# A change to a kernel

A Trainium2 kernel in raw Bass. Each change is traced through the code before it is run; then its result is given, and at the end why.

## The inputs

From the reference program:

~~~python
D_MODEL = 1024
BATCH = 1
SEQ = 256
DEPTH = 2
GRID_W = 64
CTX_LEN = 256
CHUNK = 64
SHORT_CONV = 3
GLA_HEADS = 4
GLA_DK = 128
GLA_DV = 256
GLA_GATE_RANK = 16
GLA_GATE_TAU = 16.0
SSD_HEADS = 16
SSD_HEADDIM = 64
SSD_STATE = 128
SSD_GROUPS = 2
DT_MIN = 0.001
DT_MAX = 0.1
CONF_CH = D_MODEL
CONF_KERNEL = 31
GDN_HEADS = 8
GDN_DK = 128
GDN_DV = 128
N_EXPERTS = 16
EC_CAPACITY = 2
EXPERT_FF = D_MODEL
GLA_QK = GLA_HEADS * GLA_DK
GLA_V = GLA_HEADS * GLA_DV
SSD_INNER = SSD_HEADS * SSD_HEADDIM
SSD_BC = SSD_GROUPS * SSD_STATE
GDN_QK = GDN_HEADS * GDN_DK
GDN_V = GDN_HEADS * GDN_DV
AB_SPLITS = (GLA_QK, GLA_QK, GLA_V, GLA_V, 2 * GLA_GATE_RANK, SSD_INNER, SSD_INNER, SSD_BC, SSD_BC, 2 * SSD_HEADS)
IN_AB = 2 * GLA_QK + 2 * GLA_V + 2 * GLA_GATE_RANK + 2 * SSD_INNER + 2 * SSD_BC + 2 * SSD_HEADS
AB_MIX = GLA_V + SSD_INNER
CD_SPLITS = (CONF_CH, CONF_CH, GDN_QK, GDN_QK, GDN_V, GDN_V, 2 * GDN_HEADS, 2 * GDN_HEADS)
CD_MIX = CONF_CH + GDN_V
~~~

The reference program's inputs, by name, type and shape:

~~~text
x: float32 [1, 256, 1024]
c: float32 [1, 1024]
ctx: float32 [1, 256, 1024]
c_ctx: float32 [1024]
mod_w: float32 [2, 1024, 6144]
mod_b: float32 [2, 6144]
norm1_g: float32 [2, 1024]
norm2_g: float32 [2, 1024]
ab_w_in: float32 [1, 1024, 5696]
ab_b_in: float32 [1, 5696]
ab_w_out: float32 [1, 2048, 1024]
ab_b_out: float32 [1, 1024]
gla_w_gate2: float32 [1, 2, 16, 512]
gla_b_gate2: float32 [1, 2, 512]
gla_norm_g: float32 [1, 1024]
ssd_conv_w: float32 [1, 3, 1536]
ssd_conv_b: float32 [1, 1536]
ssd_dt_bias: float32 [1, 2, 16]
ssd_a_log: float32 [1, 2, 16]
ssd_d: float32 [1, 16]
ssd_norm_g: float32 [1, 1024]
cd_w_in: float32 [1, 1024, 6176]
cd_b_in: float32 [1, 6176]
cd_w_out: float32 [1, 2048, 1024]
cd_b_out: float32 [1, 1024]
conf_dw_w: float32 [1, 31, 1024]
conf_dw_b: float32 [1, 1024]
conf_ln_g: float32 [1, 1024]
conf_ln_b: float32 [1, 1024]
gdn_conv_w: float32 [1, 3, 3072]
gdn_a_log: float32 [1, 2, 8]
gdn_dt_bias: float32 [1, 2, 8]
gdn_norm_g: float32 [1, 1024]
moe_router: float32 [2, 1024, 16]
moe_w1: float32 [2, 16, 1024, 1024]
moe_w3: float32 [2, 16, 1024, 1024]
moe_w2: float32 [2, 16, 1024, 1024]
final_norm_g: float32 [1024]
~~~

## The kernel

This version passes the check below. Parts that the changes do not touch are left out, as marked.

~~~python
from contextlib import ExitStack
import concourse.bass as bass
from concourse import mybir
ALU = mybir.AluOpType
ACT = mybir.ActivationFunctionType
F32 = mybir.dt.float32
I32 = mybir.dt.int32
BF16 = mybir.dt.bfloat16
AX = mybir.AxisListType
P = 128
D = 1024
KD = D // P
SEQ = 256
T = 2 * SEQ
NT = T // P
CH = 64
NC = T // CH
GH, GDV = 4, 256
# ... lines 19 to 35 left out
AB_GLA = [("small", 0)] + [("q", i) for i in range(4)] + [("k", i) for i in range(4)] \
    + [("v", i) for i in range(8)] + [("r", i) for i in range(8)]
AB_SSD = [("xs", i) for i in range(8)] + [("bm", 0), ("bm", 1), ("cm", 0), ("cm", 1)] + [("z", i) for i in range(8)]
# ... lines 39 to 65 left out
        self.first, self.at, self.landed = {}, {}, []
# ... lines 67 to 72 left out
def hybrid_backbone(nc, A, out):
    rg = Ring()
    with ExitStack() as ctx:
        def sem(name):
            return ctx.enter_context(nc.semaphore(name))
        def sb(name, shape, dt=F32, stack=ctx):
            return stack.enter_context(nc.sbuf_tensor(name, shape, dt))
        bank01 = ctx.enter_context(nc.psum_tensor("bank01", [P, 2, 512], F32))
        bank23 = ctx.enter_context(nc.psum_tensor("bank23", [P, 2, 512], F32))
        ps = [bank01[:, 0, :], bank01[:, 1, :], bank23[:, 0, :], bank23[:, 1, :]] \
# ... lines 83 to 106 left out
        with ExitStack() as st:
            mixA = sb("mixA", [P, 8, T], F32, st)
            with ExitStack() as s2:
                g_q = sb("g_q", [P, GH, T], F32, s2)
                g_k = sb("g_k", [P, GH, T], F32, s2)
                g_v = sb("g_v", [P, 8, NT, P], F32, s2)
                gcum = sb("gcum", [P, 8, T], F32, s2)
                ex = rstd
                e1 = sb("e1", [P, T], F32, s2)
                e3 = sb("e3", [P, T], F32, s2)
                qg = sb("qg", [P, T], F32, s2)
                attm = sb("attm", [P, 2, NT, P], F32, s2)
# ... lines 119 to 127 stand in the diff
            with ExitStack() as s2:
                zmix = sb("zmix", [P, 8, T], F32, s2)
                xs_t = sb("xs_t", [P, 8, NT, P], F32, s2)
                bmc = sb("bmc", [P, 2, T], F32, s2)
                cmc = sb("cmc", [P, 2, T], F32, s2)
                bm_t = sb("bm_t", [P, 2, NT, P], F32, s2)
                cpad = x[:, 0:3, :].rearrange("p a b -> p (a b)")[:, 0:4 * (SEQ + 2)].rearrange("p (a b c) -> p a b c", a=2, b=2)
                cacc = x[:, 4:6, :]
                s_in = sb("s_in", [P, 3, T], F32, s2)
                row1 = sb("row1", [P, T], F32, s2)
                sqb = sb("sqb", [P, T], F32, s2)
                dtT, acT, dtw, cdec, eal, albuf, nacT = [sb(f"ssd_g{i}", [P, NT, 64], F32, s2) for i in range(7)]
# ... lines 140 to 223 left out
        def sg(name):
            if name not in S:
                S[name] = sem(name)
            return S[name]
# ... lines 228 to 262 left out
        GLA_KINDS = {"small": ("plain", False, True), "q": ("plain", False, True), "k": ("plain", False, True),
                     "v": ("plain", True, True), "r": ("silu", False, True)}
        SSD_KINDS = {"z": ("silu", False, True), "xs": ("conv", True, True), "bm": ("conv", True, True),
# ... lines 266 to 281 left out
        PLAN = {"gla": plan("gla", AB_GLA, GLA_KINDS, "ab_b", 0), "ssd": plan("ssd", AB_SSD, SSD_KINDS, "ab_b", len(AB_GLA)),
# ... lines 283 to 293 left out
        counts_ssd = 1 + max(p["turn"] for p in PLAN["ssd"] if p["turn"] is not None)
        conv_turn = [p["turn"] for made in PLAN.values() for p in made if p["conv"] is not None]
        SSD_ITEMS = [(g, d, i) for g in range(2) for i in range(3) for d in range(2)]
        SSD_KV = {z: v for v, z in enumerate([-4, -2, 0, 2, 4, 6, 13, 15, 17, 19, 21, 23])}
        SSD_ACC = {z: v for v, z in enumerate([-2, 0, 2, 4, 6, 8, 16, 17, 19, 21, 23, 25])}
        SSD_EVAC = {9: [0], 10: [1], 12: [2], 16: [3], 26: [4], 27: [5], 28: [6], 32: [7]}
        def ssd_order(d, i):
            return (1, 0, 3, 2)[i] if d else i
        def heads(ap):
            return ap.rearrange("p (c a b) -> p c a b", a=2, b=64)
        def edge(d):
            return P - 1 if d == 0 else 0
        def used(layer, q, gi):
            return rg.first[f"moe{layer}"] + 12 * q + gi + 1
# ... lines 308 to 333 left out
        def _(pe):
# ... lines 335 to 337 left out
            def modulation_rows(layer, r):
                first = rg.first[f"mod{layer}{r}"]
                if layer == 0 and r == 0:
                    pe.wait_ge(sg("cond_ready"), 1)
                else:
                    pe.wait_ge(sg("mod_row_copied"), 3 * layer + r)
                for kh in range(2):
                    group_in(first + kh)
                    w = slot(first + kh).rearrange("p g (k n) -> p g k n", k=4)
                    for k in range(4):
                        for g in range(4):
                            last = mm(ps[6][32 * g:32 * g + 32, :], act_c[:, 4 * kh + k, :], w[:, g, k, :],
                                      start=(kh == 0 and k == 0), stop=(kh == 1 and k == 3),
                                      tile_position=(0, 32 * g))
                    last.then_inc(w_used, 1)
                pe.drain().then_inc(sg("mod_rows"), 1)
            def modulation_turn(layer, r):
                pe.wait_ge(sg("mod_row_copied"), 3 * layer + r + 1)
                if layer == 0 and r == 0:
                    pe.wait_ge(sg("norm_ms"), 1)
                else:
                    pe.wait_ge(sg("mod_added"), 3 * layer + r)
                    if r == 0:
                        pe.wait_ge(sg("norm_ms"), 2)
                for q in range(4):
                    nc.tensor.transpose(ps[7][:, q * P:(q + 1) * P], mrow[:, q * P:(q + 1) * P], ident[:, :])
                pe.drain().then_inc(sg("mod_turned"), 1)
            def modulation(layer, r):
                modulation_rows(layer, r)
                modulation_turn(layer, r)
# ... lines 368 to 385 left out
            def gla_gate(n):
                h, d = n // 2, n % 2
                if n == 0:
                    pe.wait_ge(consts_in, 64)
                    pe.wait_ge(sg("proj_evacuated"), 1)
                if n >= 2:
                    pe.wait_ge(sg("gla_z"), n - 1)
                mm(ps[6 + n % 2][:, :], w2p[:, 4 * d + h, :], small[:, :], start=True, stop=True).then_inc(sg("gla_gz"), 1)
            def project(made, lag=2, gates=None, ready=None, between=None):
                for j in range(len(made) + lag):
                    if between is not None:
                        between(j)
                    if j < len(made):
# ... lines 399 to 401 left out
                        if p["no"] >= 4:
                            pe.wait_ge(sg("proj_evacuated"), p["no"] - 3)
# ... lines 404 to 406 left out
                                pe.wait_ge(sg("h_ready"), ready + k + 1)
                            last = mm(ps[p["no"] % 4][:, p["c0"]:T], w[:, k, :], hT[:, k, p["c0"]:T],
                                      start=(k == 0), stop=(k == KD - 1))
# ... lines 410 to 417 stand in the diff
                        pe.wait_ge(sg("turn_ready"), m + 1)
                        if m >= 2:
                            pe.wait_ge(sg("turn_copied"), m - 1)
                        src = turn_source(p)
                        for t in range(p["c0"] // P, NT):
                            last = nc.tensor.transpose(ps[4 + m % 2][:, t * P:(t + 1) * P], src[:, t * P:(t + 1) * P], ident[:, :])
                        last.then_inc(sg("turn_done"), 1)
            def gla():
                def turn_and_match(n, d):
                    pe.wait_ge(sg("gla_gated"), n + 1)
                    for t in range(NT):
                        nc.tensor.transpose(ps[0][:, t * P:(t + 1) * P], K1[d][:, t * P:(t + 1) * P], ident[:, :])
                    for t in range(NT):
                        tt = slice(t * P, (t + 1) * P)
                        last = mm(ps[1][:, tt], K0[d][:, tt], QG[d][:, tt], start=True, stop=True, skip_group_check=True)
                    last.then_inc(sg("gla_att"), 1)
                def direction(h, d, more):
# ... lines 435 to 443 stand in the diff
                        pe.wait_ge(sg("gla_saved"), h)
                    for t in range(NT):
                        mm(ps[6 + t // 2][:, 256 * (t % 2):256 * (t % 2) + 256], attm[:, d, t, :],
                           g_v[:, bass.ds(2 * h, 2), t, :], start=(d == 0 and t % 2 == 0), stop=False, skip_group_check=True)
# ... lines 448 to 450 left out
                    for c in range(NC):
                        if c == (0 if d == 0 else 3):
                            continue
                        b = 64 * (c % 2)
                        last = mm(ps[6 + c // 4][b:b + 64, 256 * (c // 2 % 2):256 * (c // 2 % 2) + 256],
                                  QG[d][:, 64 * c:64 * c + 64], sS[:, c, :], start=False, stop=True, skip_group_check=True,
# ... lines 457 to 467 stand in the diff
                        pe.wait_ge(sg("head_mixed"), h - 1)
                    for e in range(2):
                        for t in range(NT):
                            src = (g_q if t < 2 else g_k)[:, h, (t % 2) * 256 + e * P:(t % 2) * 256 + e * P + P]
                            last = nc.tensor.transpose(ps[2 * (h % 2) + e][:, t * P:(t + 1) * P], src, ident[:, :])
                    last.then_inc(sg("head_turned"), 1)
            def ssd_gates():
# ... lines 475 to 482 left out
                pe.wait_ge(sg("proj_evacuated"), len(PLAN["gla"]) + len(PLAN["ssd"]))
# ... lines 484 to 487 left out
            def ssd():
# ... lines 489 to 526 left out
                def outputs(k, q):
# ... lines 528 to 533 left out
                    for n in range(3 * q, 3 * q + 3):
# ... lines 535 to 537 left out
                        for hp in range(2):
                            half = slice(64 * hp, 64 * hp + 64)
                            right = mats[(4 * k + 2 * hp + kind - 1) % 8][:, tiles[t]] if kind else dskI[:, 2 * k + hp, :]
                            last = mm(ps[k % 4][half, tiles[t]], xs_t[:, k, t, half], right, start=False, stop=True,
                                      skip_group_check=True, tile_position=(0, 64 * hp))
# ... lines 543 to 563 left out
            def gdn_gates():
                pe.wait_ge(sg("gate_cums"), 2)
                pe.wait_ge(sg("proj_evacuated"), sum(len(made) for made in PLAN.values()))
# ... lines 567 to 570 left out
            def gdn():
# ... lines 572 to 576 left out
                def level_r(p, l):
# ... lines 578 to 581 left out
                    for d in range(2):
                        for t in range(NT):
                            if l < 6:
                                for hf in ((0, 1), (1, 0))[d]:
                                    r = half[hf]
                                    last = mm(U4[r, d ^ hf, t, :], S[r, d, t, r], H[r, d ^ hf, t, :], start=True, stop=True,
                                              skip_group_check=True, tile_position=(64 * hf, 64 * hf))
                            else:
                                to, of = half[d], half[1 - d]
                                last = mm(U4[to, d, t, :], S[of, d, t, to], H[of, 1, t, :], start=True, stop=True,
                                          skip_group_check=True, tile_position=(64 - 64 * d, 64 * d))
                    last.then_inc(sg("gdn_R"), 1)
                def level_p(p, l):
# ... lines 595 to 602 left out
                    for d in range(2):
                        for t in range(NT):
                            if l < 6:
                                for hf in ((0, 1), (1, 0))[d]:
                                    r, v = half[hf], d ^ hf
                                    last = mm(P4[r, v, t, :], H[r, v, t, :], Rs[r, v, t, :], start=True, stop=True,
                                              skip_group_check=True, tile_position=(64 * hf, 64 * hf))
                            else:
                                r = half[d]
                                last = mm(P4[r, d, t, :], H[r, 0, t, :], Rs[r, d, t, :], start=True, stop=True,
                                          skip_group_check=True, tile_position=(64 * d, 64 * d))
# ... lines 614 to 865 left out
            def experts(layer, streams):
# ... lines 867 to 882 left out
                def product(q, gi, kh, lhs, banks):
# ... lines 884 to 886 left out
                    for k in range(4):
# ... lines 888 to 893 left out
                        for s in streams:
                            for j in range(4):
                                last = mm(ps[banks + s][32 * j:32 * j + 32, :], lhs[s][:, 4 * kh + k, 32 * j:32 * j + 32],
                                          w[:, 4 * k + j, :], start=(kh == 0 and k == 0), stop=(kh == 1 and k == 3),
                                          tile_position=(0, 32 * j))
# ... lines 899 to 986 left out
            pe.wait_ge(consts_made, 1)
            norm(T)
# ... lines 989 to 997 stand in the diff
            ssd()
            out_projection_ab()
            modulation_rows(1, 0)
            route(0, (0, 1))
            experts(0, (0, 1))
            project(PLAN["cd"], ready=2 * KD, between=modulation_between)
# ... lines 1004 to 1009 left out
        def _(act):
# ... lines 1011 to 1014 left out
            def modulation(layer, r):
                act.wait_ge(sg("mod_rows"), 3 * layer + r + 1)
                if 3 * layer + r:
                    act.wait_ge(sg("mod_turned"), 3 * layer + r)
                act.drain()
                A_(mrow[:, :], ps[6][:, :], ACT.Copy).then_inc(sg("mod_row_copied"), 1)
            def norm(i, layer, which, cw):
                if i == 0:
                    act.wait_ge(consts_in, 48)
                    for k in range(KD // 2):
                        A_(hT[:, k, T - cw:T], x[:, k, T - cw:T], ACT.Square).then_inc(sg("norm_squares"), 1)
                act.wait_ge(sg("norm_ms"), i + 1)
                A_(rstd[:, T - cw:T], rstd[:, T - cw:T], ACT.Sqrt).then_inc(sg("norm_root"), 1)
                if i == 0:
                    modulation(0, 0)
# ... lines 1030 to 1032 left out
                for k in range(KD):
                    act.wait_ge(sg("norm_scaled"), 8 * i + k + 1)
                    for s in range(2):
                        if s == 0 and cw < T:
                            continue
                        cc = slice(s * SEQ, (s + 1) * SEQ)
# ... lines 1039 to 1044 stand in the diff
                A_(gz, ps[6 + n % 2][:, :], ACT.Identity, bias=col("gla_bg", 4 * d + h)).then_inc(sg("gla_z"), 1)
            def gla_softplus(n):
                act.wait_ge(sg("gla_absz"), n + 1)
                A_(gu, gu, ACT.Exp, scale=-1.0)
                if n:
                    act.wait_ge(sg("gla_scanned"), n)
                act.drain()
                A_(gl, gu, ACT.Ln, bias=1.0).then_inc(sg("gla_lnz"), 1)
            def project(made, dest, conv_bias=None, gates=False, between=None):
# ... lines 1054 to 1067 left out
                for j, p in enumerate(made):
                    bank, c0 = ps[p["no"] % 4], p["c0"]
                    act.wait_ge(sg("proj_done"), p["no"] + 1)
                    if p["how"] == "conv":
# ... lines 1072 to 1077 left out
                        A_(conv_pad(p)[:, s0:2, 1:SEQ + 1], bank[:, c0:T].rearrange("p (s t) -> p s t", t=SEQ), ACT.Identity,
                           bias=p["bias"]).then_inc(sg("proj_evacuated"), 1)
                        act.drain().then_inc(sg("conv_in"), 1)
                    elif p["how"] in ("gate", "glu"):
# ... lines 1082 to 1084 left out
                        A_(gsig[i % 2] if p["how"] == "gate" else gval[i % 2], bank[:, SEQ:T],
                           ACT.Sigmoid if p["how"] == "gate" else ACT.Identity, bias=p["bias"]).then_inc(sg("proj_evacuated"), 1)
                        if p["how"] == "glu":
                            act.drain().then_inc(sg("glu_in"), 1)
                    elif p["turn"] is not None:
                        if p["turn"] >= 2:
                            act.wait_ge(sg("turn_done"), p["turn"] - 1)
                        A_(turn_source(p), bank[:, :], ACT.Identity, bias=p["bias"]).then_inc(sg("proj_evacuated"), 1)
                        act.drain().then_inc(sg("turn_ready"), 1)
# ... lines 1094 to 1103 stand in the diff
                    if j >= 4 and made[j - 4]["kind"] in ("k", "q") and made[j - 4]["turn"] is not None:
                        kq_squares(made[j - 4])
                    if between is not None:
# ... lines 1107 to 1112 left out
            def gate_softplus(j):
                if j % 8 == 7 and j // 8 + 1 in CD_MODS:
                    modulation(1, CD_MODS[j // 8 + 1])
# ... lines 1116 to 1122 left out
                if j == 6:
                    act.wait_ge(sg("sp_abs"), 2)
                    A_(alogx[0:64, :], cols[0:64, COL_AT["gdn_alog"]:COL_AT["gdn_alog"] + 1], ACT.Exp)
                    A_(g_u[0:64, :], g_u[0:64, :], ACT.Exp, scale=-1.0).then_inc(sg("sp_u"), 1)
# ... lines 1127 to 1129 left out
            def gdn_gates():
# ... lines 1131 to 1136 left out
                A_(ekd, ekd, ACT.Exp).then_inc(sg("gate_exps"), 1)
            def gdn():
                def cleared(n):
# ... lines 1140 to 1145 left out
                    A_(Fb[n % 2], one, ACT.Copy).then_inc(sg("gdn_Ip"), 1)
                def level(p, l):
# ... lines 1148 to 1150 left out
                    A_(Rs, U4, ACT.Copy).then_inc(sg("gdn_Rs"), 1)
                def far_blocks(p):
# ... lines 1153 to 1158 left out
                    A_(Yt[64:128, 1, :, 0:64], P4[64:128, 1, :, :], ACT.Copy).then_inc(sg("gdn_Y6"), 1)
                def decay(n, d):
# ... lines 1161 to 1168 left out
                    A_(e, e, ACT.Exp, scale=-1.0).then_inc(sg("gdn_E"), 1)
                def keys(n, d):
# ... lines 1171 to 1173 left out
                    A_(kcs[n % 3][:, T * d:T * d + T], ps[4 + d], ACT.Copy).then_inc(sg("gdn_kc"), 1)
                def queries(n):
# ... lines 1176 to 1181 left out
                    A_(qc, ps[4][:, 0:SEQ], ACT.Copy).then_inc(sg("gdn_kc"), 1)
# ... lines 1183 to 1194 left out
                def conformer_squares(it, ks):
                    if it != KD - 1:
                        return
                    for k in ks:
                        act.wait_ge(sg("conf_centered"), k + 1)
                        A_(csq[k], conf[:, k, :], ACT.Square).then_inc(sg("conf_squares"), 1)
# ... lines 1201 to 1225 left out
                for k in range(KD):
                    act.wait_ge(sg("conf_scaled"), k + 1)
                    A_(conf[:, k, :], conf[:, k, :], ACT.Silu, bias=col("conf_bb", k), scale=col("conf_g", k)).then_inc(sg("conf_done"), 1)
# ... lines 1229 to 1240 left out
            def route(layer, streams):
                n = 2 * len(streams)
                for m in range(2 * n):
                    t = (NT - n) + m // 2
                    act.wait_ge(sg("htok_turned"), 8 * layer + m + 1)
                    A_(htok[:, t, 512 * (m % 2):512 * (m % 2) + 512], ps[1 + m % 2][:, :], ACT.Copy).then_inc(sg("htok_copied"), 1)
                    if m == 1:
                        act.wait_ge(sg("logits_shifted"), layer + 1)
                        A_(aff[:, NT - n:NT, :], aff[:, NT - n:NT, :], ACT.Exp).then_inc(sg("aff_exp"), 1)
            def experts(layer, streams):
                def gather(q, b):
# ... lines 1252 to 1255 left out
                    A_(xg[q % 2][s][:, 4 * half:4 * half + 4, :], ps[(4, 7)[b % 2]].rearrange("p (k c) -> p k c", k=4),
                       ACT.Copy).then_inc(sg("moe_xg"), 1)
# ... lines 1258 to 1265 left out
                def turned(q, hf):
                    act.wait_ge(sg("moe_turned"), 2 * (Q * layer + q) + hf + 1)
                    for s in streams:
                        last = A_(hidT[s][:, 4 * hf:4 * hf + 4, :], ps[(5 if hf == 0 else 0) + s].rearrange("p (b c) -> p b c", b=4), ACT.Copy)
                    last.then_inc(sg("moe_tcopied"), 1)
# ... lines 1271 to 1291 left out
                for dt in range(KD):
                    act.wait_ge(sg("moe_added"), 8 * (Q * layer + Q - 1) + dt + 1)
                    A_(hT[:, dt, cc], x[:, dt, cc], ACT.Square).then_inc(sg("norm_squared"), 1)
            def ssd_softplus(j):
                if j == 13:
                    act.wait_ge(sg("sp_abs"), 1)
                    A_(alog_e[64:128, :], cols[64:128, COL_AT["ssd_alog"]:COL_AT["ssd_alog"] + 1], ACT.Exp)
                    A_(sp_u[64:128, :], sp_u[64:128, :], ACT.Exp, scale=-1.0).then_inc(sg("sp_u"), 1)
# ... lines 1300 to 1302 left out
            def ssd_gates():
# ... lines 1304 to 1307 left out
                A_(dtw[:, :, :], dtw[:, :, :], ACT.Exp).then_inc(sg("gate_exps"), 1)
                modulation(0, 2)
            def ssd():
# ... lines 1311 to 1321 left out
                def square(c):
# ... lines 1323 to 1325 left out
                    A_(squared[c % 4], zmix[:, c, :], ACT.Square).then_inc(sg("ssd_squares"), 1)
# ... lines 1327 to 1330 left out
                for c in range(7):
                    square(c)
                root(0)
# ... lines 1334 to 1372 stand in the diff
                if p["kind"] == "small":
                    return small[:, :]
                if p["kind"] == "og":
# ... lines 1376 to 1378 left out
                return {"q": g_q, "k": g_k, "r": mixA, "z": zmix, "bm": bmc, "cm": cmc}[p["kind"]][:, p["i"], :]
            def ssd_conv_bias(p):
                return col("ssd_cb", {"xs": 0, "bm": 8, "cm": 10}[p["kind"]] + p["i"])
            act.dma_start(dsk[:, :], A["ssd_d"].broadcast_to([P, SH])).then_inc(consts_in, 16)
# ... lines 1383 to 1414 left out
        def _(dve):
            V = nc.vector
            def modulation(layer, r):
                dve.wait_ge(sg("mod_turned"), 3 * layer + r + 1)
                src = ps[7][:, :].rearrange("p (q g s) -> p g q s", q=4, g=4)[:, :, :, 0:2]
                bias = col(f"mod_b{layer}", 16 * r, 16).rearrange("p (g q) -> p g q", g=4).unsqueeze(3).broadcast_to([P, 4, 4, 2])
                V.tensor_tensor(modT[:, layer, 4 * r:4 * r + 4, :, :], src, bias, ALU.add)
                dve.drain().then_inc(sg("mod_added"), 1)
                if r != 1:
                    w = r // 2
                    sc = modT[:, layer, 6 * w + 2:6 * w + 4, :, :].rearrange("p a b s -> p (a b) s")
                    g = col("norm1" if w == 0 else "norm2", 8 * layer, 8).unsqueeze(2).broadcast_to([P, KD, 2])
                    V.scalar_tensor_tensor(afac[:, layer, w, :, :], sc, 1.0, g, ALU.add, ALU.mult).then_inc(sg("afac_ready"), 1)
# ... lines 1428 to 1431 left out
            def norm(i, cw):
# ... lines 1433 to 1436 left out
                V.tensor_scalar(rstd[:, c0:T], norm_bank(i)[:, 0:cw], 1.0 / D, 1e-6, ALU.mult, ALU.add).then_inc(sg("norm_ms"), 1)
                dve.wait_ge(sg("norm_root"), i + 1)
                V.reciprocal(rstd[:, c0:T], rstd[:, c0:T])
# ... lines 1440 to 1445 stand in the diff
                V.tensor_scalar(gm, gz, 0.0, None, ALU.min)
                V.scalar_tensor_tensor(gu, gz, -1.0, gz, ALU.mult, ALU.max).then_inc(sg("gla_absz"), 1)
            def gla_sums(n):
                dve.wait_ge(sg("gla_lnz"), n + 1)
                V.tensor_tensor(gm, gm, gl, ALU.subtract)
                dve.drain()
                rev = (lambda a: a) if n % 2 == 0 else (lambda a: a[:, ::-1])
                V.tensor_tensor_scan(rev(gcum[:, n, :]), rst64[:, :], rev(gm), 0.0, ALU.mult, ALU.add).then_inc(sg("gla_scanned"), 1)
            def project(made, dest, taps=None, gates=False, between=None):
# ... lines 1455 to 1463 left out
                for j in range(len(made) + 2):
# ... lines 1465 to 1470 left out
                    if j < len(made) and made[j]["how"] == "conv":
# ... lines 1472 to 1489 left out
                        V.scalar_tensor_tensor(to, pad[:, s0:2, 0:SEQ], w[0], to, ALU.mult, ALU.add)
                        dve.drain()
                        V.scalar_tensor_tensor(to, pad[:, s0:2, 2:SEQ + 2], w[2], to, ALU.mult, ALU.add).then_inc(sg("conv_done"), 1)
                    if j >= 2 and made[j - 2]["turn"] is not None:
# ... lines 1494 to 1503 stand in the diff
                        between(j)
            def gate_softplus(j):
                rows = slice(0, 64)
                if j % 8 == 2 and j // 8 in CD_MODS:
                    modulation(1, CD_MODS[j // 8])
                if j == 2:
                    dve.wait_ge(sg("proj_evacuated"), PLAN["cd"][0]["no"] + 1)
                    V.tensor_scalar(g_z[rows], small[rows, :], cols[rows, COL_AT["gdn_dtb"]:COL_AT["gdn_dtb"] + 1], None, ALU.add)
# ... lines 1512 to 1531 left out
            def gdn_gates():
                dve.drain().then_inc(sg("conf_ready"), 1)
                dve.wait_ge(sg("kq_squared"), 1)
                V.tensor_scalar(rkq[:, :, :], rkq[:, :, :], 1e-6, None, ALU.add).then_inc(sg("root_in"), 1)
# ... lines 1536 to 1542 left out
                V.tensor_tensor(ekd, egl2, gcT, ALU.subtract).then_inc(sg("gate_gap"), 1)
# ... lines 1544 to 1552 left out
            def gdn():
# ... lines 1554 to 1557 left out
                def keys(n):
# ... lines 1559 to 1564 left out
                    V.tensor_tensor(k_t[:, n, :, :], k_t[:, n, :, :],
                                    skT[:, :, 0, n:n + 1].broadcast_to([P, NT, P]), ALU.mult).then_inc(sg("gdn_Kt"), 1)
# ... lines 1567 to 1571 left out
                def level(p, l):
# ... lines 1573 to 1576 left out
                    for mask, to, name in ((hmask, Hb[(l + 1) % 3], "gdn_H"), (fmask, Fb[p % 2], "gdn_F")):
                        V.copy_predicated(to, mask[:, l, :].unsqueeze(1).unsqueeze(1).broadcast_to([P, 2, NT, 64]), P4).then_inc(sg(name), 1)
# ... lines 1579 to 1602 left out
                def state(s, i):
# ... lines 1604 to 1608 left out
                    for d in range(2):
                        kv = ps[6][:, P * d:P * d + P]
# ... lines 1611 to 1635 left out
                def conformer_center(it, ks):
                    if it == KD - 1:
                        for k in ks:
                            V.tensor_tensor(conf[:, k, :], conf[:, k, :], rstd[:, 0:SEQ], ALU.subtract).then_inc(sg("conf_centered"), 1)
                def conformer_spread(it):
                    if it == KD - 1:
                        dve.wait_ge(sg("conf_sums"), 2)
                        V.tensor_scalar(rstd[:, 0:SEQ], ps[5][:, 0:SEQ], 1.0 / D, 1e-5, ALU.mult, ALU.add).then_inc(sg("root_in"), 1)
# ... lines 1644 to 1724 left out
            def route(layer, streams):
# ... lines 1726 to 1737 left out
                V.tensor_tensor(aff[:, tl, :], lg, over_experts(rowst[:, 0, tl]), ALU.subtract).then_inc(sg("logits_shifted"), 1)
# ... lines 1739 to 1785 left out
            def experts(layer, streams):
# ... lines 1787 to 1792 left out
                def add(q, steps):
# ... lines 1794 to 1809 left out
            def softplus_head(rows, u, w, to):
                dve.wait_ge(sg("sp_u"), 1 if rows.start else 2)
                V.tensor_scalar(w[rows], u[rows], 1.0, None, ALU.add).then_inc(sg("sp_w"), 1)
# ... lines 1813 to 1825 left out
            def ssd_gates():
# ... lines 1827 to 1854 left out
                V.tensor_tensor(dtw[:, :, :], ps[2][:, 0:256].rearrange("p (t r) -> p t r", t=NT), acT[:, :, :], ALU.subtract).then_inc(sg("gate_gap"), 1)
# ... lines 1856 to 1859 left out
            def ssd():
# ... lines 1861 to 1870 left out
                def item_state(v):
# ... lines 1872 to 1879 left out
                    if i:
                        V.tensor_tensor(new, new, ps[6], ALU.add).then_inc(sg("ssd_state"), 1)
# ... lines 1882 to 1893 left out
                def mean(g):
                    dve.wait_ge(sg("ssd_sums"), 4 * g + 4)
                    V.tensor_scalar(rstd[:, :], ps[6 - 2 * g], 1.0 / 512, 1e-6, ALU.mult, ALU.add).then_inc(sg("root_in"), 1)
                def scale(g):
# ... lines 1898 to 1912 left out
                        item_scale(SSD_KV[z - 1])
                mean(0)
                scale(0)
# ... lines 1916 to 1946 stand in the diff
                    for a, b in zip(order, order[1:]):
                        kv = ps[2 + a // 2][:, 256 * (a % 2):256 * (a % 2) + 256]
                        if a == order[0]:
                            last = V.tensor_scalar(sS[:, b, :], kv, ones[:, 0:1], None, ALU.mult)
                        else:
                            last = V.scalar_tensor_tensor(sS[:, b, :], sS[:, a, :], egl[:, d, a:a + 1], kv, ALU.mult, ALU.add)
# ... lines 1953 to 1975 stand in the diff
                dve.drain()
                for h in range(GH):
                    for a in range(2):
                        oh = (g_k if a else g_q)[:, h, :].rearrange("p (t e) -> p t e", t=2)
                        last = V.tensor_tensor(oh, oh, ssq[:, a, h, :].unsqueeze(2).broadcast_to([P, 2, GDV]), ALU.mult)
                    last.then_inc(sg("head_normed"), 1)
                for h in range(GH):
# ... lines 1983 to 2023 left out
        def _(pool):
# ... lines 2025 to 2050 left out
            def ssd():
                def skip_blocks(g):
                    G.tensor_tensor(dskI[:, 8 * g:8 * g + 8, :], ident[:, :].unsqueeze(1).broadcast_to([P, 8, P]),
                                    dsk[:, 8 * g:8 * g + 8].unsqueeze(2).broadcast_to([P, 8, P]), ALU.mult).then_inc(sg("ssd_skip"), 1)
# ... lines 2055 to 2113 left out
            def gdn():
# ... lines 2115 to 2140 left out
                def masked_decay(n):
# ... lines 2142 to 2146 left out
                    G.tensor_tensor(aqk[n % 3].rearrange("p (d t c) -> p d t c", d=2, t=2), ES[n % 2][:, :, 2:4, :],
                                    emask[:, :, :].unsqueeze(2).broadcast_to([P, 2, 2, P]), ALU.mult).then_inc(sg("gdn_EM"), 1)
                def decayed_queries(n):
# ... lines 2150 to 2153 left out
                    G.tensor_tensor(q, q, qc.unsqueeze(1).broadcast_to([P, 2, SEQ]), ALU.mult).then_inc(sg("gdn_qcs"), 1)
# ... lines 2155 to 2181 left out
    def put(name, vec, at=0):
# ... lines 2183 to 2199 left out
    for dst, src, n in AB_SMALL:
# ... lines 2201 to 2215 left out
    for dst, src, n in CD_SMALL:
# ... lines 2217 to 2278 left out
~~~

## The check

Each version is built for the chip and then run in the instruction-level simulator with its race detector on. The run must end, and the outputs must be finite and agree with the reference within bounds. A version can fail by a data race, a semaphore race, a deadlock, NaN or inf, wrong values, a read of memory that it has not written, or a refusal by the build. The simulator fills memory that was never written with NaN and refuses most reads of bytes that still belong to an earlier tile.

## Change 1, to the kernel above

~~~diff
--- before.py
+++ after.py
@@ -119,9 +119,10 @@
                 egl = sb("egl", [P, 2, NC], F32, s2)
                 m_gla = sb("m_gla", [P, 2, P], I32, s2)
                 kk = x[:, 0:2, :]
-                kdt = x[:, 2:4, :].rearrange("p a (b c d) -> p (a b) c d", b=2, c=2)
+                kdt = x[:, 2, :].rearrange("p (t d) -> p t d", d=P)
                 sS = x[:, 4:8, :].rearrange("p a (b e) -> p (a b) e", b=2)
                 ssq = sb("ssq", [P, 2, GH, 2], F32, s2)
+                gsq = sb("gsq", [P, GDV], F32, s2)
                 w2p = kk.rearrange("p a (b c) -> p (a b) c", c=P)
                 QG, K0, K1 = [qg[:, :], e1[:, :]], [kk[:, 0, :], e3[:, :]], [kk[:, 1, :], ex[:, :]]
                 gz, gm, gu, gl = qg[:, :], attm[:, 0, :, :].rearrange("p t i -> p (t i)"), attm[:, 1, :, :].rearrange("p t i -> p (t i)"), ex[:, :]
@@ -410,8 +411,8 @@
                         last.then_inc(sg("proj_done"), 1)
                         if p["last"]:
                             pe.drain().then_inc(w_used, 1)
-                    if gates and j % 3 == 1 and j < 24:
-                        gates(j // 3)
+                    if gates and j % 2 == 1 and j < 16:
+                        gates(j // 2)
                     if j >= lag and made[j - lag]["turn"] is not None:
                         p = made[j - lag]
                         m = p["turn"]
@@ -435,9 +436,11 @@
                     n = 2 * h + d
                     pe.wait_ge(sg("gla_kdt"), n + 1)
                     pe.wait_ge(sg("gla_S"), n)
-                    for c in range(NC):
-                        last = mm(ps[2 + c // 2][:, 256 * (c % 2):256 * (c % 2) + 256], kdt[:, c // 2, c % 2, :],
-                                  g_v[:, bass.ds(2 * h, 2), c // 2, :], start=True, stop=True, skip_group_check=True)
+                    for c in (0, 3, 2, 1, 4, 7, 6, 5):
+                        b = 64 * (c % 2)
+                        last = mm(ps[2 + c // 2][:, 256 * (c % 2):256 * (c % 2) + 256], kdt[b:b + 64, c // 2, :],
+                                  g_v[b:b + 64, bass.ds(2 * h, 2), c // 2, :], start=True, stop=True, skip_group_check=True,
+                                  tile_position=(b, 0))
                     last.then_inc(sg("gla_kv"), 1)
                     pe.wait_ge(sg("gla_masked"), n + 1)
                     if d == 0:
@@ -457,11 +460,13 @@
                                   tile_position=(0, b))
                     last.then_inc(sg("gla_o"), 1)
                 turn_and_match(0, 0)
-                with pe.Fori(0, GH - 1) as h:
+                for h in range(GH - 1):
                     direction(h, 0, True)
                     direction(h, 1, True)
                 direction(GH - 1, 0, True)
                 direction(GH - 1, 1, False)
+                pe.wait_ge(sg("gla_saved"), GH)
+                modulation_rows(0, 1)
                 for h in range(GH):
                     pe.wait_ge(sg("head_normed"), h + 1)
                     if h >= 2:
@@ -989,9 +994,10 @@
             modulation(0, 0)
             project(PLAN["gla"], gates=gla_gate, ready=0)
             pe.wait_ge(sg("gla_zeroed"), 1)
+            pe.wait_ge(sg("proj_evacuated"), len(PLAN["gla"]))
             gla()
+            modulation_turn(0, 1)
             pe.wait_ge(sg("head_mixed"), GH)
-            modulation(0, 1)
             project(PLAN["ssd"])
             ssd_gates()
             modulation(0, 2)
@@ -1039,6 +1045,13 @@
                         last = A_(hT[:, k, cc], hT[:, k, cc], ACT.Identity, bias=mod(layer, 3 * which, k, s),
                                   scale=afac[:, layer, which, k, s:s + 1])
                     last.then_inc(sg("h_ready"), 1)
+            def gla_exps(n, d):
+                g = gcum[:, bass.ds(n, 1), :].rearrange("p a c -> p (a c)")
+                act.wait_ge(sg("gla_gap"), n + 1)
+                A_(QG[d], g, ACT.Exp, scale=1.0 / 16)
+                A_(K0[d], g, ACT.Exp, scale=-1.0 / 16)
+                A_(egl[:, d, :], g.rearrange("p (c j) -> p c j", j=CH)[:, :, CH - 1 if d == 0 else 0], ACT.Exp, scale=1.0 / 16)
+                A_(K1[d], K1[d], ACT.Exp, scale=1.0 / 16).then_inc(sg("gla_exps"), 1)
             def gla_logits(n):
                 h, d = n // 2, n % 2
                 act.wait_ge(sg("gla_gz"), n + 1)
@@ -1094,10 +1107,12 @@
                     else:
                         A_(dest(p), bank[:, c0:T], ACT.Silu if p["how"] == "silu" else ACT.Identity,
                            bias=p["bias"]).then_inc(sg("proj_evacuated"), 1)
-                    if gates and j % 3 == 1:
-                        gla_logits(j // 3)
-                    if gates and j % 3 == 2:
-                        gla_softplus(j // 3)
+                    if gates and j % 2 == 1 and j < 16:
+                        gla_logits(j // 2)
+                    if gates and j % 2 == 0 and 2 <= j <= 16:
+                        gla_softplus(j // 2 - 1)
+                    if gates and j == 18:
+                        gla_exps(0, 0)
                     if waiting is not None:
                         finish_conv(waiting)
                     waiting = p if p["how"] == "conv" else None
@@ -1334,39 +1349,33 @@
                 square(7)
                 root(1)
             def gla():
-                def exps(n, d):
-                    g = gcum[:, bass.ds(n, 1), :].rearrange("p a c -> p (a c)")
-                    act.wait_ge(sg("gla_gap"), n + 1)
-                    A_(QG[d], g, ACT.Exp, scale=1.0 / 16)
-                    A_(K0[d], g, ACT.Exp, scale=-1.0 / 16)
-                    A_(egl[:, d, :], g.rearrange("p (c j) -> p c j", j=CH)[:, :, CH - 1 if d == 0 else 0], ACT.Exp, scale=1.0 / 16)
-                    A_(K1[d], K1[d], ACT.Exp, scale=1.0 / 16).then_inc(sg("gla_exps"), 1)
                 def save(h):
                     A_(g_q[:, bass.ds(h, 1), :].rearrange("p a c -> p (a c)"), ps[6][:, :], ACT.Copy)
                     A_(g_k[:, bass.ds(h, 1), :].rearrange("p a c -> p (a c)"), ps[7][:, :], ACT.Copy).then_inc(sg("gla_saved"), 1)
+                    act.drain()
+                    for a, o in enumerate((g_q, g_k)):
+                        for t in range(2):
+                            last = A_(gsq[:, :], o[:, bass.ds(h, 1), GDV * t:GDV * t + GDV].rearrange("p a c -> p (a c)"), ACT.Square,
+                                      accum_out=ssq[:, a, bass.ds(h, 1), t:t + 1].rearrange("p a c -> p (a c)"))
+                    last.then_inc(sg("head_squares"), 1)
                 def turned(n):
                     act.wait_ge(sg("gla_att"), n + 1)
                     src = ps[0][:, :].rearrange("p (t d) -> p t d", t=NT)
-                    A_(kdt[0:64, :, 0, :], src[0:64], ACT.Copy)
-                    A_(kdt[64:128, :, 1, :], src[64:128], ACT.Copy).then_inc(sg("gla_kdt"), 1)
+                    A_(kdt, src, ACT.Copy).then_inc(sg("gla_kdt"), 1)
+                turned(0)
                 act.wait_ge(sg("turn_done"), 8)
-                exps(0, 0)
-                turned(0)
-                exps(1, 1)
+                gla_exps(1, 1)
                 turned(1)
                 with act.Fori(1, GH) as h:
                     act.wait_ge(sg("gla_o"), 2 * h - 1)
-                    exps(2 * h, 0)
+                    gla_exps(2 * h, 0)
                     turned(2 * h)
                     act.wait_ge(sg("gla_o"), 2 * h)
                     save(h - 1)
-                    exps(2 * h + 1, 1)
+                    gla_exps(2 * h + 1, 1)
                     turned(2 * h + 1)
                 act.wait_ge(sg("gla_o"), 2 * GH)
                 save(GH - 1)
-                act.drain()
-                A_(x[:, 0:4, :], g_q[:, :, :], ACT.Square)
-                A_(x[:, 4:8, :], g_k[:, :, :], ACT.Square).then_inc(sg("head_squares"), 1)
                 act.wait_ge(sg("root_in"), 1)
                 A_(ssq[:, :, :, :], ssq[:, :, :, :], ACT.Sqrt).then_inc(sg("root_out"), 1)
             def dest(p):
@@ -1440,6 +1449,25 @@
                 dve.drain()
                 for k in range(KD):
                     V.tensor_tensor(hT[:, k, c0:T], x[:, k, c0:T], rstd[:, c0:T], ALU.mult).then_inc(sg("norm_scaled"), 1)
+            def row_of(v, i):
+                return v[:, bass.ds(i, 1), :].rearrange("p a c -> p (a c)")
+            def gla_gap(n, d):
+                g3 = row_of(gcum, n).rearrange("p (c j) -> p c j", j=CH)
+                edge = CH - 1 if d == 0 else 0
+                V.tensor_tensor(K1[d].rearrange("p (c j) -> p c j", j=CH), g3[:, :, edge:edge + 1].broadcast_to([P, NC, CH]),
+                                g3, ALU.subtract).then_inc(sg("gla_gap"), 1)
+            def gla_gated(n, h, d):
+                dve.wait_ge(sg("gla_exps"), n + 1)
+                V.scalar_tensor_tensor(QG[d], row_of(g_q, h), float(P) ** -0.5, QG[d], ALU.mult, ALU.mult)
+                V.tensor_tensor(K0[d], row_of(g_k, h), K0[d], ALU.mult)
+                V.tensor_tensor(K1[d], row_of(g_k, h), K1[d], ALU.mult).then_inc(sg("gla_gated"), 1)
+            def gla_begin():
+                dve.drain()
+                V.memset(sS[:, :, :], 0.0)
+                V.memset(attm[:, :, :, :], 0.0)
+                dve.drain().then_inc(sg("gla_zeroed"), 1)
+                dve.wait_ge(sg("gla_gz"), 2 * GH)
+                gla_gap(0, 0)
             def gla_magnitude(n):
                 dve.drain()
                 dve.wait_ge(sg("gla_z"), n + 1)
@@ -1494,10 +1522,14 @@
                         p = made[j - 2]
                         dve.wait_ge(sg("turn_done"), p["turn"] + 1)
                         V.tensor_copy(dest(p), ps[4 + p["turn"] % 2][:, p["c0"]:T].rearrange("p (t c) -> p t c", c=P)).then_inc(sg("turn_copied"), 1)
-                    if gates and 1 <= j < 24 and j % 3 == 1:
-                        gla_magnitude(j // 3)
-                    if gates and j >= 3 and j % 3 == 0:
-                        gla_sums(j // 3 - 1)
+                    if gates and j % 2 == 1 and j < 16:
+                        gla_magnitude(j // 2)
+                    if gates and j % 2 == 0 and 2 <= j <= 16:
+                        gla_sums(j // 2 - 1)
+                    if gates and j == 17:
+                        gla_begin()
+                    if gates and j == 19:
+                        gla_gated(0, 0, 0)
                     if j in glu_at:
                         conformer_taps(*glu_at[j])
                     if between is not None:
@@ -1916,31 +1948,19 @@
                 mean(1)
                 scale(1)
             def gla():
-                def row_of(v, i):
-                    return v[:, bass.ds(i, 1), :].rearrange("p a c -> p (a c)")
-                def gap(n, d):
-                    g3 = row_of(gcum, n).rearrange("p (c j) -> p c j", j=CH)
-                    edge = CH - 1 if d == 0 else 0
-                    V.tensor_tensor(K1[d].rearrange("p (c j) -> p c j", j=CH), g3[:, :, edge:edge + 1].broadcast_to([P, NC, CH]),
-                                    g3, ALU.subtract).then_inc(sg("gla_gap"), 1)
-                def gated(n, h, d):
-                    dve.wait_ge(sg("gla_exps"), n + 1)
-                    V.scalar_tensor_tensor(QG[d], row_of(g_q, h), float(P) ** -0.5, QG[d], ALU.mult, ALU.mult)
-                    V.tensor_tensor(K0[d], row_of(g_k, h), K0[d], ALU.mult)
-                    V.tensor_tensor(K1[d], row_of(g_k, h), K1[d], ALU.mult).then_inc(sg("gla_gated"), 1)
                 def direction(h, d, more):
                     n = 2 * h + d
                     if more:
                         if d == 1:
-                            gap(n + 1, 0)
+                            gla_gap(n + 1, 0)
                         else:
-                            gap(n + 1, 1)
+                            gla_gap(n + 1, 1)
                     dve.wait_ge(sg("gla_att"), n + 1)
                     V.tensor_copy(mrow[:, 0:1], ones[:, 0:1])
                     V.copy_predicated(attm[:, d, :, :], m_gla[:, d:d + 1, :].broadcast_to([P, NT, P]),
                                       ps[1][:, :].rearrange("p (t i) -> p t i", t=NT)).then_inc(sg("gla_masked"), 1)
                     if more:
-                        gated(n + 1, h + d, 1 - d)
+                        gla_gated(n + 1, h + d, 1 - d)
                     dve.wait_ge(sg("gla_kv"), n + 1)
                     dve.wait_ge(sg("gla_o"), n)
                     order = [0, 1, 2, 3, 4, 5, 6, 7] if d == 0 else [3, 2, 1, 0, 7, 6, 5, 4]
@@ -1953,23 +1973,12 @@
                         if b != order[-1]:
                             dve.drain()
                     last.then_inc(sg("gla_S"), 1)
-                dve.drain()
-                V.memset(kdt[:, :, :, :], 0.0)
-                V.memset(sS[:, :, :], 0.0)
-                V.memset(attm[:, :, :, :], 0.0)
-                dve.drain().then_inc(sg("gla_zeroed"), 1)
-                gap(0, 0)
-                gated(0, 0, 0)
                 with dve.Fori(0, GH - 1) as h:
                     direction(h, 0, True)
                     direction(h, 1, True)
                 direction(GH - 1, 0, True)
                 direction(GH - 1, 1, False)
-                dve.wait_ge(sg("head_squares"), 1)
-                for a in range(2):
-                    V.tensor_reduce(ssq[:, a, :, :].rearrange("p h t -> p (h t)"), x[:, 4 * a:4 * a + 4, :].rearrange("p a (t e) -> p (a t) e", t=2),
-                                    AX.X, ALU.add)
-                dve.drain()
+                dve.wait_ge(sg("head_squares"), GH)
                 V.tensor_scalar(ssq[:, :, :, :], ssq[:, :, :, :], 1.0 / GDV, 1e-6, ALU.mult, ALU.add).then_inc(sg("root_in"), 1)
                 dve.wait_ge(sg("root_out"), 1)
                 V.reciprocal(ssq[:, :, :, :], ssq[:, :, :, :])
~~~

### Trace

1. Hunks in order.
- Buffers: `kdt` becomes `x[:, 2, :]` as [P, NT, P]; `gsq` [P, 256] is added.
- PE `project`: gates go from every third item to odd j below 16.
- PE kv: order (0,3,2,1,4,7,6,5), K=64 slices, `tile_position=(b, 0)`, `ps[2..5]`.
- PE `gla`: Fori becomes range; `modulation_rows(0, 1)` follows a wait on `gla_saved` GH.
- PE main: wait on `proj_evacuated` 25; `modulation_turn(0, 1)` precedes the `head_mixed` wait.
- ACT: `gla_exps` is hoisted and run at j == 18; logits/softplus cadence 2; `save` squares into `ssq` by `accum_out`; `turned` is one copy; the big squares are gone.
- DVE: helpers hoisted; `gla_begin` at j=17, `gla_gated(0,0,0)` at j=19; memset of `kdt` and the `tensor_reduce` are gone; wait on `head_squares` GH.

2. AB_GLA has 1+4+4+8+8 = 25 items: small 0, q 1-4, k 5-8, v 9-16, r 17-24. Gates: PE j=1,3,..,15 gives n=0..7. ACT logits run at j=1..15 odd, softplus at j=2..16 even (n=0..7). DVE magnitude is at 1..15, sums at 2..16. All eight values are covered once.

3. Does `gz` get overwritten early? `gla_logits(n)` has only the `gla_gz` wait. ACT at j=2n runs `gla_softplus(n-1)`, which waits `gla_absz` >= n, incremented by DVE's last reader of `gz`. Then j=2n+1 writes it. For n=3: `gla_absz` 3 is awaited at j=6, the write is at j=7. `gm` and `gu`: DVE j=2n runs `gla_sums(n-1)` after `gla_lnz` >= n, so ACT has finished with `gu`, and magnitude begins with a drain. `gl` is guarded by `gla_scanned`.

4. Banks 6 and 7: gate(n) waits `gla_z` >= n-1, the read of gate n-2. For n=7 that is 6, from ACT j=11, reached before PE j=15. No cycle here.

5. Deadlock at the tail? DVE j=17 copies turn 6 (made[15]); PE produces it at its j=17 from `turn_ready` 7 (ACT j=15). `gla_begin` waits `gla_gz` 8, from PE j=15. `gla_gap` then reaches 1. ACT j=18 waits `proj_done` 19 and `gla_gap` 1. PE j=18 needs `proj_evacuated` 15. DVE j=18 needs `turn_done` 8 from PE j=18, whose `turn_copied` 6 came at DVE j=16. DVE j=19 waits `gla_exps` 1 from ACT j=18. Everything advances.

6. Overwrites by the early start. `K1[0]` = `kk[:, 1, :]` overlays `w2p`, read by the gate matmuls: `dve.wait_ge(sg("gla_gz"), 2 * GH)` orders it. ACT's write of `kk[:, 0, :]` and `qg` comes after `gla_gap`, hence after that wait and after magnitude 7. Zeroing `attm` (`gm`, `gu`) follows sums(7) and a drain; ACT's last read of `gu` is behind `gla_lnz` 8. `gcum` 0 was scanned long before.
`turn_source` is not printed. It cannot be `qg` or `kk`, which the passing schedule keeps live during turns; `act.wait_ge(sg("turn_done"), 8)` still stands before `gla_exps(1, 1)` writes e1, e3 and ex. Whether it lies in `x[:, 4:8]` is not visible.

7. PE entering `gla`: banks 0-3 may still be under ACT evacuation, since `gla_gated` now comes early. The added wait `proj_evacuated` >= 25 closes that. Banks 4 and 5 and `g_v`: the last copy, turn 7, is at DVE j=18, before `gla_gated` 1 at j=19, which `turn_and_match(0, 0)` awaits. Banks 6/7: `gla_exps` 1 follows logits 7 on ACT. `g_q`, `g_k` head 0 were evacuated at ACT j=1 and 5, before `gla_exps` 1.

8. Is unzeroed `kdt` read unwritten? `A_(kdt, src, ACT.Copy)` writes all 128 partitions and four tiles. The kv product takes rows b..b+63 only, matching chunk c in tile c//2; lhsT [64,128], rhs [64,256], output 128 partitions by 256. That is the old zero-padded sum exactly. Overwrite of `kdt` by turned(n+1) waits `gla_att` n+2, which PE issues after kv(n), and matmuls complete in program order.

9. Row tiles. c=0: bank 2, rows 0; c=3: bank 3, rows 64; c=2: bank 3, rows 0; c=1: bank 2, rows 64; then 4: bank 4, 7: bank 5, 6: bank 5, 5: bank 4. The simultaneous pairs (0,3), (2,1), (4,7), (6,5) take different banks. But c=3 and then c=2 are neighbours in one bank, in different row tiles and the same quadrants. The Trainium skill's PSUM page says such writes must not be at the same time and raise a collision. Row tile 0 is busy with c=0 until about when c=3 ends, so the overlap is only a few nanoseconds of skew. The same holds for 7 then 6. On silicon this is a possible fault. Whether the race detector counts two writes of one in-order engine as a conflict is not shown. `start=True` in each half of a bank clears bits only, and no half is accumulated later, so values hold.

10. `save(h)`: copies, `act.drain()`, then four squares. For a=0,1 and t=0,1, the slice 256t..256t+255 of head h sums into `ssq[:, a, h, t]`, the layout the old reduce gave. The accumulator output writes `ssq`, so no earlier content is needed. `gsq` is written four times by one FIFO engine and never read. DVE's wait of GH=4 matches four increments: h=0,1,2 in the loop and 3 after. Nothing squares into `x` any more, so `sS` and `kdt` stay intact for late PE reads. Any unseen engine waiting on `head_squares` 1 cannot be judged.

11. `modulation_rows(0, 1)` waits `mod_row_copied` 1 and writes `ps[6]` after `gla_saved` 4, so ACT has read it. Ring order is unchanged, since `gla` takes no groups. `modulation_turn(0, 1)` needs `mod_row_copied` 2 from ACT. ACT's call is unseen; if after `gla()`, it needs `root_in` from DVE, which needs only `head_squares` 4. No loop through PE. DVE's `mrow[:, 0:1]` writes precede `root_in`, so they are ordered before that copy. `ps[7]` is free after the saves. PE has already issued `head_turned` 4 when it blocks, so DVE can mix.

12. Fori to range on PE: h becomes 0,1,2; `bass.ds(2*h, 2)` takes an int as it does for GH-1. `wait_ge(..., 0)` at h=0 is met at once. PE semaphore values are the same.

13. Space grows by 1024 bytes per partition for `gsq`; the total cannot be formed from the printed lines.

14. Weighing: the early tail start is covered by the `gla_gz`, `proj_evacuated` and j=18/j=19 orders; the squares, chunk products and modulation split hold. What remains is the row-tile neighbour in one bank (step 9), which could be reported as a bank conflict, and the unseen `turn_source`. The riskiest new access is the first write of `ps[0]` in `turn_and_match(0, 0)`, closed by `pe.wait_ge(sg("proj_evacuated"), len(PLAN["gla"]))`. A pass is expected; should it fail, the row-tile bank conflict is the most likely cause.

Verdict before the run: it passes the check (chance of passing: 75 in 100).

### Result

The version failed with a data race.

~~~text
PsumBankConflict: PSUM bank conflict (core 0): PE WRITE(bank23) and the earlier PE WRITE(bank23) both use PSUM bank 3, partitions 0-31, and nothing orders them: the earlier instruction is PE instruction #294 and engine PE is only synchronized with PE instructions through #292. PSUM collision: two Tensor Engine matmuls from different row tiles (stationary operands at SBUF partitions 64 and 0, tiling mode 64x128) write the same PSUM bank quadrant (partitions 0-127 and 0-127) without ordering. The PE array runs different row tiles of one tiling mode concurrently; on trn2 this is NRT error 1004 (PSUM_COLLISION) at 4 or more fp32 columns per matmul and silently wrong sums at 1-2 columns.
Prior Instruction I-724 :  PE Matmult out=[dt.float32@bank23_set+768:[[1024, 128], [1, 256]]] in=[dt.float32@g_v_set+262272:[[4096, 64], [512, 2], [1, 128]], dt.float32@x_set+263296:[[4096, 64], [1, 128]]] start_tensor_calc=True stop_tensor_calc=True tile_size=(64, 128) tile_position=(64, 0) 
Current Instruction I-725 :  PE Matmult out=[dt.float32@bank23_set+512:[[1024, 128], [1, 256]]] in=[dt.float32@g_v_set+128:[[4096, 64], [512, 2], [1, 128]], dt.float32@x_set+1152:[[4096, 64], [1, 128]]] start_tensor_calc=True stop_tensor_calc=True tile_size=(64, 128) tile_position=(0, 0) 
~~~

## Why change 1 failed

Another version passed the same check. Against the failing version (the hunks that bear on the fault; 2 others are left out):

~~~diff
--- before.py
+++ after.py
@@ -300,6 +301,8 @@
         SSD_EVAC = {9: [0], 10: [1], 12: [2], 16: [3], 26: [4], 27: [5], 28: [6], 32: [7]}
         def ssd_order(d, i):
             return (1, 0, 3, 2)[i] if d else i
+        def gla_kv_at(c):
+            return ps[2 + 2 * (c % 2) + c // 4][:, 256 * (c // 2 % 2):256 * (c // 2 % 2) + 256]
         def heads(ap):
             return ap.rearrange("p (c a b) -> p c a b", a=2, b=64)
         def edge(d):
@@ -436,9 +439,9 @@
                     n = 2 * h + d
                     pe.wait_ge(sg("gla_kdt"), n + 1)
                     pe.wait_ge(sg("gla_S"), n)
-                    for c in (0, 3, 2, 1, 4, 7, 6, 5):
+                    for c in range(NC):
                         b = 64 * (c % 2)
-                        last = mm(ps[2 + c // 2][:, 256 * (c % 2):256 * (c % 2) + 256], kdt[b:b + 64, c // 2, :],
+                        last = mm(gla_kv_at(c), kdt[b:b + 64, c // 2, :],
                                   g_v[b:b + 64, bass.ds(2 * h, 2), c // 2, :], start=True, stop=True, skip_group_check=True,
                                   tile_position=(b, 0))
                     last.then_inc(sg("gla_kv"), 1)
@@ -1965,7 +1968,7 @@
                     dve.wait_ge(sg("gla_o"), n)
                     order = [0, 1, 2, 3, 4, 5, 6, 7] if d == 0 else [3, 2, 1, 0, 7, 6, 5, 4]
                     for a, b in zip(order, order[1:]):
-                        kv = ps[2 + a // 2][:, 256 * (a % 2):256 * (a % 2) + 256]
+                        kv = gla_kv_at(a)
                         if a == order[0]:
                             last = V.tensor_scalar(sS[:, b, :], kv, ones[:, 0:1], None, ALU.mult)
                         else:
~~~

The failing pair is in the PE loop `for c in (0, 3, 2, 1, 4, 7, 6, 5):`. With `b = 64 * (c % 2)` and `tile_position=(b, 0)`, odd c runs in row tile 64 and even c in row tile 0. The output is `ps[2 + c // 2]`, so c=3 and c=2 both write bank 3. The message matches: I-724 has tile position (64, 0) and writes at offset 768, which is c=3. I-725 has (0, 0) and writes at 512, which is c=2. Their column halves differ, but bank and quadrants are the same, and no wait stands between them.

The rule is on the Trainium skill's PSUM page and in the message: different row tiles of one tiling mode must not write one bank × quadrant at the same time, and software must order them. The code before the change used all 128 rows of a zero-padded `kdt`, so no row tiles existed there.

The repair's `gla_kv_at` puts even c in banks 2 and 3 and odd c in banks 4 and 5. The two row tiles then never share a bank within a pass, and `pe.wait_ge(sg("gla_S"), n)` separates passes. The DVE read follows with `kv = gla_kv_at(a)`. This cures the fault. A chip is exposed too: the page measured error 1004 at four or more fp32 columns, and these matmuls write 256. That this exact skew overlaps on a chip was not run.

The trace in hindsight. Step 9 found the exact pair, c=3 then c=2, and cited the right rule, then did not count it as a failure. It treated the matmuls as simultaneous pairs (0,3), (2,1), and assumed that the overlap would be only a few nanoseconds of skew and that the detector might excuse writes of one in-order engine. Neither assumption was checked against a printed ordering. The loop has one increment, after its last matmul, and no wait between c=3 and c=2. The PSUM page measured this collision between two TensorE writes, so queue order is no protection. Step 14 then forecast a pass over a hazard it had left open.

Step 10 closed the repeated write of `gsq` because ACT is a FIFO engine. That is issue order, not completion. The message says nothing about this write, so the run does not show whether it would have passed.

To carry over. When a full-height matmul is split into row tiles, list each output's bank and row tile in issue order. Two different row tiles of one tiling mode in one bank × quadrant need a real ordering between them, because PE queue order and disjoint columns do not supply one.
